# A change to a kernel

A Trainium2 kernel in Tile for eight cores. Each change is traced through the code before it is run; then its result is given, and at the end why.

## The inputs

From the reference program:

~~~python
D_MODEL = 2048
BATCH = 1
SEQ = 256
DEPTH = 1
DEC_BATCH = 1
DEC_SEQ = 256
PAST_LEN = 128
D_MIX = D_MODEL
W_RG = D_MIX // 2
RG_BLOCKS = 4
RG_BS = W_RG // RG_BLOCKS
RG_C = 8.0
CONV_W = 4
CONV_LEFT = 2
GLA_HEADS = 4
GLA_DV = (D_MIX - W_RG) // GLA_HEADS
GLA_DK = GLA_DV // 2
GK_RANK = 16
GATE_NORM = 16.0
CHUNK = 64
D_FF = 4 * D_MODEL
EPS = 1e-6
QK_W = GLA_HEADS * GLA_DK
V_W = GLA_HEADS * GLA_DV
P_IN = 2 * W_RG + 2 * QK_W + 2 * V_W + 2 * GK_RANK
kernel_name = 'hymba_style_rglru_gla_encoder'
_drawn_inputs = setup_float32
def setup_float32(seed: int = 0) -> dict:
    key = jax.random.key(0)
    ks = jax.random.split(key, 32)
    f32 = jnp.float32
    def nrm(k, shape, scale):
        return scale * jax.random.normal(k, shape, f32)
    def gain(k, n):
        return 1.0 + 0.05 * jax.random.normal(k, (DEPTH, n), f32)
    def lam(k):
        u = jax.random.uniform(k, (DEPTH, W_RG), f32, 0.9, 0.999)
        sg = u ** (1.0 / RG_C)
        return jnp.log(sg) - jnp.log1p(-sg)
    return {
        'x_prompt': jax.random.normal(ks[0], (BATCH, SEQ, D_MODEL), f32),
        'x_sample': jax.random.normal(ks[1], (DEC_BATCH, DEC_SEQ, D_MODEL), f32),
        'norm_mix_pre': gain(ks[2], D_MODEL),
        'w_in': nrm(ks[3], (DEPTH, D_MODEL, P_IN), D_MODEL ** -0.5),
        'rg_conv_w': nrm(ks[4], (DEPTH, CONV_W, W_RG), CONV_W ** -0.5),
        'rg_conv_b': nrm(ks[5], (DEPTH, W_RG), 0.02),
        'rg_a_w_fwd': nrm(ks[6], (DEPTH, RG_BLOCKS, RG_BS, RG_BS), RG_BS ** -0.5),
        'rg_a_b_fwd': nrm(ks[7], (DEPTH, W_RG), 0.02),
        'rg_i_w_fwd': nrm(ks[8], (DEPTH, RG_BLOCKS, RG_BS, RG_BS), RG_BS ** -0.5),
        'rg_i_b_fwd': nrm(ks[9], (DEPTH, W_RG), 0.02),
        'rg_lambda_fwd': lam(ks[10]),
        'rg_a_w_bwd': nrm(ks[11], (DEPTH, RG_BLOCKS, RG_BS, RG_BS), RG_BS ** -0.5),
        'rg_a_b_bwd': nrm(ks[12], (DEPTH, W_RG), 0.02),
        'rg_i_w_bwd': nrm(ks[13], (DEPTH, RG_BLOCKS, RG_BS, RG_BS), RG_BS ** -0.5),
        'rg_i_b_bwd': nrm(ks[14], (DEPTH, W_RG), 0.02),
        'rg_lambda_bwd': lam(ks[15]),
        'gla_gk_w_fwd': nrm(ks[16], (DEPTH, GK_RANK, QK_W), GK_RANK ** -0.5),
        'gla_gk_b_fwd': nrm(ks[17], (DEPTH, QK_W), 0.1),
        'gla_gk_w_bwd': nrm(ks[18], (DEPTH, GK_RANK, QK_W), GK_RANK ** -0.5),
        'gla_gk_b_bwd': nrm(ks[19], (DEPTH, QK_W), 0.1),
        'gla_norm': gain(ks[20], GLA_DV),
        'w_out': nrm(ks[21], (DEPTH, D_MIX, D_MODEL), D_MIX ** -0.5),
        'norm_mix_post': gain(ks[22], D_MODEL),
        'norm_ffn_pre': gain(ks[23], D_MODEL),
        'w_up': nrm(ks[24], (DEPTH, D_MODEL, D_FF), D_MODEL ** -0.5),
        'w_down': nrm(ks[25], (DEPTH, D_FF, D_MODEL), D_FF ** -0.5),
        'norm_ffn_post': gain(ks[26], D_MODEL),
    }
def setup_float32(seed=0):
    import zlib
    import numpy as np
    out = dict(_drawn_inputs(seed))
    spreads = {}
    factors = {'rg_a_b_fwd': 40.523,
     'rg_i_b_fwd': 23.885,
     'rg_a_b_bwd': 42.371,
     'rg_i_b_bwd': 21.993,
     'gla_gk_b_fwd': 3.536,
     'gla_gk_b_bwd': 3.623}
    for name, (base, spread) in spreads.items():
        noise = np.random.default_rng([zlib.crc32(name.encode()), seed]).standard_normal(out[name].shape)
        drawn = base * np.exp(spread * noise) if base else spread * noise
        out[name] = __import__('jax').numpy.asarray(drawn.astype(out[name].dtype))
    for name, factor in factors.items():
        out[name] = (out[name] * factor).astype(out[name].dtype)
    return out
def setup_inputs():
    return {k: jnp.asarray(v).astype(jnp.bfloat16) for k, v in setup_float32(0).items()}
~~~

## The kernel

This version passes the check below. Parts that the changes do not touch are left out, as marked.

~~~python
import ml_dtypes
import numpy as np
import concourse.bass as bass
from concourse import mybir
F32 = mybir.dt.float32
BF = mybir.dt.bfloat16
ACT = mybir.ActivationFunctionType
OP = mybir.AluOpType
G8 = [list(range(8))]
D = 2048
EPS = 1e-6
NB = ("core_a", "core_b")
ALL = ("core_a", "core_b", "hbm")
def input_shard_spec():
    s = {
        "rg_conv_w": (None, None, NB),
        "rg_conv_b": (None, NB),
        "gla_gk_w_fwd": (None, None, NB),
        "gla_gk_w_bwd": (None, None, NB),
        "gla_gk_b_fwd": (None, NB),
        "gla_gk_b_bwd": (None, NB),
        "w_up": (None, None, ALL),
# ... lines 23 to 32 left out
    ident = np.eye(128, dtype=np.float32)
# ... lines 34 to 51 left out
def kernel(tc, ins, outs):
    nc = tc.nc
    V, S, P, T, Q = nc.vector, nc.scalar, nc.gpsimd, nc.tensor, nc.sync
    pid = nc.partition_id()
# ... lines 56 to 58 left out
    xs = [ins["x_prompt"], ins["x_sample"]]
    cm_d = nc.inline_tensor(_consts(), name="c_cm")
    ET = mybir.EngineType
    with tc.sbuf_pool(name="sb", bufs=1) as pool, tc.sbuf_pool(name="wk", bufs=2) as wk, \
# ... lines 63 to 65 left out
        def sb(shape, dt, name, tag=None):
            return pool.tile(shape, dt, name=name, tag=tag or name)
        def mm_tile():
            return pm.tile([128, 512], F32, name="mm")
# ... lines 70 to 72 left out
        def prow_load(ap, n):
            nonlocal r0
            prm_ops.append((r0, n, ap))
            r0 += n
            return r0 - n
        def rows(nm):
            return ins[nm][0].rearrange("(m c) -> m c", c=128)
# ... lines 80 to 91 left out
        P.dma_start(out=idt[:], in_=cm_d[:, 0:128])
        cmb = sb([128, 844], BF, "cmb")
        ident, maskX, maskY = idt[:], cmb[:, 128:256], cmb[:, 256:320]
        Z, ZA = cmb[:, 320:456], cmb[:, 456:588]
        w_in = ins["w_in"][0].rearrange("(k p) c -> p k c", p=128)
        def win(off, n, name, eng=Q, split=1):
            t = sb([128, 16, n], BF, name)
            for i in range(split):
                ks = slice(i * 16 // split, (i + 1) * 16 // split)
                eng.dma_start(out=t[:, ks], in_=w_in[:, ks, off])
            return t
# ... lines 103 to 106 left out
        P.dma_start(out=prow[:], in_=ins["norm_mix_pre"][0].rearrange("(r c) -> r c", c=128))
        P.dma_start(out=gkw[0:16, 0, :], in_=ins["gla_gk_w_fwd"][0])
        P.dma_start(out=gkw[16:32, 1, :], in_=ins["gla_gk_w_bwd"][0])
        for i, (a, n, ap) in enumerate(prm_ops):
            (S if i < 3 else P).dma_start(out=prm_r[a // 12][a % 12:a % 12 + n, :], in_=ap)
        rgw = [sb([128, 2, 256], BF, "rgw%d" % i) for i in range(4)]
        def load_rgw(i):
            nm = "rg_%s_w_%s" % (("a", "i")[i % 2], ("fwd", "bwd")[i // 2])
            Q.dma_start(out=rgw[i][:], in_=ins[nm][0, 0].rearrange("(k p) c -> p k c", p=128))
        x_sb = sb([128, 2, D], BF, "x_sb")
        def load_x(s):
            for a in range(2):
                Q.dma_start(out=x_sb[:, a, :], in_=xs[s][0, a * 128:(a + 1) * 128, :], cond=(s_id == s))
        load_x(0)
        load_x(1)
        w_rx = win(bass.ds(n256, 256), 256, "w_rx", S, 2)
        prow2 = sb([18, 128], BF, "prow2")
        Q.dma_start(out=prow2[0:16, :], in_=rows("norm_ffn_pre"))
        Q.dma_start(out=prow2[16:18, :], in_=rows("gla_norm"))
        w_qk = sb([128, 2, 16, 128], BF, "w_q")
        Q.dma_start(out=w_qk[:, 0], in_=w_in[:, :, bass.ds(n128 + 2048, 128)])
        for i in range(4):
            load_rgw(i)
        w_gt = win(bass.ds(n256 + 1024, 256), 256, "w_gt", Q, 2)
        Q.dma_start(out=w_qk[:, 1], in_=w_in[:, :, bass.ds(n128 + 2560, 128)])
        w_q, w_k = w_qk[:, 0], w_qk[:, 1]
        w_g = win(bass.ds(n256 + 4096, 256), 256, "w_g")
        w_v = win(bass.ds(n256 + 3072, 256), 256, "w_v")
        Q.dma_start(out=cmb[:, 128:844], in_=cm_d[:, 128:844])
        wpost = sb([128, 512], BF, "wpost")
        def load_wpost(j):
            Q.dma_start(out=wpost[j::4], in_=ins["norm_mix_post"][0:1, j * 512:(j + 1) * 512].to_broadcast([32, 512]))
        wfin = sb([128, 256], BF, "wfin")
        def load_wfin(j):
            Q.dma_start(out=wfin[j::8], in_=ins["norm_ffn_post"][0:1, j * 256:(j + 1) * 256].to_broadcast([16, 256]))
        xres = sb([128, 2, 512], BF, "xres")
        for s in range(2):
            Q.dma_start(out=xres[s * 64:s * 64 + 64, :, :],
                        in_=xs[s][0, bass.ds(pid * 32, 32), :].rearrange("(h t) (j f) -> (t j) h f", h=2, j=4))
            load_wpost(2 * s)
            load_wpost(2 * s + 1)
        w_o = sb([128, 4, D], BF, "w_o")
        wod = ins["w_out"][0]
        for h in range(2):
            Q.dma_start(out=w_o[:, 2 * h:2 * h + 2, :],
                        in_=wod[bass.ds(n256 + 1024 * h, 256), :].rearrange("(k p) c -> p k c", p=128))
        w_u = sb([128, 16, 1024], BF, "w_u")
        wud = ins["w_up"][0].rearrange("(k p) c -> p k c", p=128)
        def load_wu(eng, c):
            eng.dma_start(out=w_u[:, :, c * 256:(c + 1) * 256], in_=wud[:, :, c * 256:(c + 1) * 256])
        for c in range(2):
            load_wu(Q, c)
            for j in range(4):
                load_wfin(4 * c + j)
        epsb = sb([128, 1], F32, "epsb")
        V.memset(epsb[:], EPS)
        oneb = sb([128, 1], F32, "oneb")
        V.memset(oneb[:], 16.0 + 2.0 ** -19)
        dum = sb([128, 1], F32, "dum")
        S.activation(dum[:], epsb[:], ACT.Abs_reciprocal_sqrt)
        onesf = sb([128, 128], F32, "onesf")
        V.memset(onesf[:], 1.0)
# ... lines 169 to 172 left out
        PC = sb([128, 2, 257], F32, "PC")
# ... lines 174 to 176 left out
        V.memset(xp[:, :, 258:259], 0.0)
        warm = wk.tile([128, D], BF, name="part")
        V.memset(warm[:, 0:512], 0.0)
        pw = mm_tile()
        def warm_up(n):
            for _ in range(n):
                T.matmul(pw[:], warm[:, 0:128], warm[:, 0:512], start=True, stop=True)
        warm_up(4)
        identf = sb([128, 128], F32, "identf")
        V.tensor_copy(identf[:], ident)
        wpT = sb([128, 16], F32, "wpT")
        t0 = ps.tile([128, 16], BF, name="small")
        T.transpose(t0[:], prow[:], ident[0:16, 0:16])
        V.tensor_copy(wpT[:], t0[:])
        warm_up(4)
        xT = sb([128, 16, 256], BF, "xT")
        ss = sb([128, 4], F32, "ss")
        tps = [pm.tile([128, 4, 2, 128], BF, name="mm") for _ in range(4)]
        pl = pt.tile([32, 256], F32, name="tp")
        def squares(a, i):
            junk = wk.tile([128, D], BF, name="part")
            S.activation(junk[:, 0:1024], x_sb[:, a, i * 1024:(i + 1) * 1024], ACT.Square,
                         accum_out=ss[:, 2 * i + a:2 * i + a + 1])
        for a in range(2):
            ts = slice(a * 128, (a + 1) * 128)
            for g in range(4):
                for k in range(4):
                    kk = g * 4 + k
                    T.transpose(tps[g][:, k, a, :], x_sb[:, a, kk * 128:(kk + 1) * 128], ident)
                if g == 3:
                    for k in range(4):
                        kk = g * 4 + k
                        S.activation(xT[:, kk, ts], tps[g][:, k, a, :], ACT.Copy, scale=wpT[:, kk:kk + 1])
                else:
                    V.tensor_tensor(xT[:, g * 4:g * 4 + 4, ts], tps[g][:, :, a, :],
                                    wpT[:, g * 4:g * 4 + 4].unsqueeze(2).to_broadcast([128, 4, 128]), OP.mult)
            if a == 0:
                squares(0, 0)
        for a in range(2):
            ts = slice(a * 128, (a + 1) * 128)
            for k in range(16):
                T.matmul(pl[:, ts], w_lr[:, k, :], xT[:, k, ts], start=(k == 0), stop=(k == 15))
        squares(0, 1)
        squares(1, 0)
        junk = wk.tile([128, D], BF, name="part")
        xh = x_sb[:, 1, 1024:2048]
        V.tensor_tensor_reduce(junk[:, 0:1024], xh, xh, 1.0, 0.0, OP.mult, OP.add, ss[:, 3:4])
        V.tensor_tensor(ss[:, 0:2], ss[:, 0:2], ss[:, 2:4], OP.add)
        rt = sb([128, 2], F32, "rt")
        S.activation(rt[:], ss[:, 0:2], ACT.Abs_reciprocal_sqrt, bias=epsb[:], scale=1.0 / D)
        S.activation(dum[:], epsb[:], ACT.Exp)
        def proj(w, m0, m, ps_out):
            for k in range(16):
                T.matmul(ps_out, w[:, k, m0:m0 + m], xT[:, k, :], start=(k == 0), stop=(k == 15))
        def half(m):
            return slice(m * 256, (m + 1) * 256)
        px = [mm_tile() for _ in range(2)]
        prm = sb([128, 24], F32, "prm")
        def prm_load(i):
            t1 = ps.tile([128, 12], BF, name="small")
            T.transpose(t1[:], prm_r[i][:], ident[0:12, 0:12])
            V.tensor_copy(prm[:, i * 12:i * 12 + 12], t1[:])
        prm_load(0)
        dg = sb([128, 2, 128], F32, "dg")
        rbp = ps.tile([128, 256], F32, name="small")
        for a in range(2):
            V.tensor_scalar(dg[:, a, :], identf[:], rt[:, a:a + 1], None, OP.mult)
        cdg = sb([128, 8, 128], BF, "cdg")
        for i in range(8):
            V.tensor_scalar(cdg[:, i, :], ident, prm[:, i_cw + i:i_cw + i + 1], None, OP.mult)
        for kb in range(2):
            for m in range(2):
                for k in range(kb * 8, kb * 8 + 8):
                    T.matmul(px[m][:, 0:256], w_rx[:, k, m * 128:(m + 1) * 128], xT[:, k, :], start=(k == 0), stop=(k == 15))
                if kb == 1 and m == 0:
                    for a in range(2):
                        T.matmul(rbp[:, a * 128:(a + 1) * 128], onesf[:], dg[:, a, :], start=True, stop=True)
                    rb = sb([128, 256], F32, "rb")
                    V.tensor_copy(rb[:], rbp[:])
# ... lines 256 to 281 left out
        qk = sb([128, 2, 256], F32, "qk")
# ... lines 283 to 290 left out
        Rr = sb([128, 2, 2, 128], F32, "Rr")
# ... lines 292 to 328 left out
        EF = [EF_t[:, i] for i in range(2)]
        FF = [sb([128, 2, 256], BF, "FF%d" % i) for i in range(2)]
        FX = [[sb([128, 128], BF, "FX%d%d" % (i, d)) for d in range(2)] for i in range(2)]
# ... lines 332 to 334 left out
        def factors(i, eng):
            eng.tensor_tensor(FF[i][:], qk[:, i, :].unsqueeze(1).to_broadcast([128, 2, 256]), EF[i], OP.mult)
            for d in range(2):
                blk = 1 - d if i == 0 else d
                eng.tensor_scalar(FX[i][d][:], FF[i][:, d, blk * 128:blk * 128 + 128], cx[:, d, blk:blk + 1], None, OP.mult)
# ... lines 340 to 360 left out
        bsum8 = sb([128, 128], F32, "bsum8")
        V.tensor_copy(bsum8[:], cmb[:, 716:844])
        prm2 = sb([128, 18], F32, "prm2")
        t2_ = ps.tile([128, 18], BF, name="small")
        T.transpose(t2_[:], prow2[:], ident[0:18, 0:18])
        V.tensor_copy(prm2[:], t2_[:])
        wfT = prm2[:, 0:16]
# ... lines 368 to 374 left out
        A = [sb([128, 256], BF, "A%d" % j) for j in range(2)]
        mm = lambda o, l, r: T.matmul(o, l, r, start=True, stop=True)
        def scores(blk):
            qF, kF, qB, kB = [FF[i][:, d, blk * 128:(blk + 1) * 128] for d, i in ((0, 0), (0, 1), (1, 0), (1, 1))]
            pa = pt.tile([128, 192], F32, name="tp")
# ... lines 380 to 384 left out
            t2 = wk.tile([128, 64], BF, name="t2")
# ... lines 386 to 392 left out
        def vproj(a, n=1):
            w = 256 // n
            for i in range(n):
                pv = mm_tile()
                for k in range(16):
                    T.matmul(pv[:, 0:w], xT[:, k, a * 128:(a + 1) * 128], w_v[:, k, i * w:(i + 1) * w],
                             start=(k == 0), stop=(k == 15))
                S.activation(vt[:, a, i * w:(i + 1) * w], pv[:, 0:w], ACT.Copy, scale=rt[:, a:a + 1])
        us = {}
        def rg_u(d, m):
            c = d * 2 + m
            us[d, m] = wk.tile([128, 256], F32, name="u_", bufs=4)
            P.tensor_tensor(us[d, m][:], ix_t[:, c], rs_t[:, c], OP.mult)
        def rg_scan(m):
            for d in range(2):
                u, a_ = us[d, m], a_t[:, d * 2 + m]
                if d == 0:
                    V.tensor_tensor_scan(u[:], a_, u[:], 0.0, OP.mult, OP.add)
                else:
                    V.tensor_tensor_scan(u[:, ::-1], a_[:, ::-1], u[:, ::-1], 0.0, OP.mult, OP.add)
            hm = wk.tile([128, 256], F32, name="hsum")
            V.tensor_tensor(hm[:], us[0, m][:], us[1, m][:], OP.add)
            return hm
        mixT = sb([128, 4, 2, 8, 16], BF, "mixT")
        def tok(ap):
            return ap.rearrange("p (s h t) -> p s h t", s=8, h=2)
        def mix(i):
            return mixT[:, i, :, :, :].rearrange("p h s t -> p s h t")
# ... lines 421 to 436 left out
        po_t = [mm_tile(), pt.tile([128, 256], F32, name="tp")]
        pcsA = [mm_tile() for _ in range(4)] + [pt.tile([128, 256], F32, name="tp")]
        def wout(pcs, h, ks, c):
            lo, hi = ((0, 512), (512, 1024), (1024, 1536), (1536, 1792), (1792, 2048))[c]
            for k in ks:
                T.matmul(pcs[c][:, 0:hi - lo], mixT[:, k, h, :, :].rearrange("p s t -> p (s t)"),
                         w_o[:, k, lo:hi], start=(k == 0), stop=(k == 3))
# ... lines 444 to 452 left out
        pss = ps.tile([128, 256], F32, name="small")
        for m in range(2):
            T.matmul(pss[:], onesb[:], osq[:, m, :], start=(m == 0), stop=(m == 1))
        ro = sb([128, 256], F32, "ro")
        S.activation(ro[:], pss[:], ACT.Abs_reciprocal_sqrt, scale=1.0 / 256, bias=epsb[:])
        for c in range(5):
            wout(pcsA, 0, (1,), c)
# ... lines 460 to 462 left out
        for m in range(2):
            V.tensor_tensor(mix(2 + m), tok(og[:, m, :]), tok(ro[:]), OP.mult)
        w_d = [sb([128, 8, 512], BF, "w_d%d" % c, tag=("w_gt", "w_g", "w_v", "xT")[c]) for c in range(4)]
        wdd = ins["w_down"][0].rearrange("(k p) c -> p k c", p=128)
        def load_wd(eng, c):
            eng.dma_start(out=w_d[c][:], in_=wdd[:, :, c * 512:(c + 1) * 512])
        x1 = sb([128, 4, 256], F32, "x1")
        e2 = sb([128, 4], F32, "e2")
        hall = [sb([128, 4096], BF, "hall%d" % h, tag=("hall0", "rg_all")[h]) for h in range(2)]
        rcvm_t = sb([128, 2, D], BF, "rcvm", tag="w_q")
        uT = sb([128, 8, 2, 256], BF, "uT", tag="x_sb")
        def evac(i, out, in_):
            if i % 2:
                S.copy(out, in_)
            else:
                V.tensor_copy(out, in_)
        def a2a(cc, rcv, part, sem):
            return cc.remote_dma_broadcast_einops(rcv, part, remote_sem=sem,
                                                  rearrange="R (S t) f -> S (R t) f", sizes={"t": 16})
        pieces = ((0, 1), (1, 1), (2, 2))
        def hpiece(h, i):
            q0, nq = pieces[i]
            return hall[h][:, q0 * 1024:(q0 + nq) * 1024].rearrange("p (r f) -> p r f", r=8)
        def keep_warm(n, rhs):
            pw = mm_tile()
            for _ in range(n):
                T.matmul(pw[:], ident, rhs, start=True, stop=True)
        with tc.collective(replica_groups=G8, shared_outs=[rcvm_t[:], hall[0][:], hall[1][:]], sems=11) as cc:
            sems = list(cc.sems)
            pmx = {}
            def mid_sel(h, js):
                if h not in pmx:
                    pmx[h] = [pt.tile([128, 256], F32, name="tp") for _ in range(2)]
                for j in js:
                    for i in range(2):
                        T.matmul(pmx[h][i][:], ZA[:, 3 - j:131 - j], rcvm_t[:, h, j * 512 + i * 256:j * 512 + i * 256 + 256],
                                 start=(j == 0), stop=(j == 3))
            def finish_mid(h):
                s1 = wk.tile([128, 2], F32, name="s1m")
                jk = wk.tile([128, 512], BF, name="jk")
                tm = wk.tile([128, 512], F32, name="tm")
                for i in range(2):
                    S.activation(jk[:, half(i)], pmx[h][i][:], ACT.Square, accum_out=s1[:, i:i + 1])
                    V.tensor_tensor(tm[:, half(i)], pmx[h][i][:], wpost[:, half(i)], OP.mult)
                yield
                pst = ps.tile([128, 1], F32, name="small")
                for i in range(2):
                    T.matmul(pst[:], bsum[:], s1[:, i:i + 1], start=(i == 0), stop=(i == 1))
                r1 = wk.tile([128, 1], F32, name="r1")
                S.activation(r1[:], pst[:], ACT.Abs_reciprocal_sqrt, scale=1.0 / D, bias=epsb[:])
                x1b = wk.tile([128, 512], BF, name="x1b")
                hT = sb([128, 4, 4, 32], BF, "hT%d" % h)
                incs = []
                def xpart(i):
                    q0, nq = pieces[i]
                    cs = slice(q0 * 128, (q0 + nq) * 128)
                    V.scalar_tensor_tensor(x1b[:, cs], tm[:, cs], r1[:], xres[:, h, cs], OP.mult, OP.add)
                xpart(0)
                xpart(1)
                yield
                for i, (q0, nq) in enumerate(pieces):
                    tp = pt.tile([128, 2, 128], BF, name="tp")
                    for q in range(nq):
                        T.transpose(tp[:, q, :], x1b[:, (q0 + q) * 128:(q0 + q + 1) * 128], ident)
                    V.tensor_tensor(hT[:, q0:q0 + nq].rearrange("p q j s -> p q j s"),
                                    tp[:, 0:nq].rearrange("p q (s j) -> p q j s", j=4),
                                    wfT.rearrange("p (j q) -> p q j", j=4)[:, q0:q0 + nq].unsqueeze(3)
                                    .to_broadcast([128, nq, 4, 32]), OP.mult)
                    incs.append(cc.remote_dma_broadcast_einops(
                        hpiece(h, i), hT[:, q0:q0 + nq].rearrange("p q j s -> p (q j s)"),
                        remote_sem=sems[5 + 3 * h + i], repeat="R p f -> S p R f"))
                    if i == 0:
                        xpart(2)
                    yield
                x1h = sb([128, 512], F32, "x1h%d" % h, tag=("qk", "Rr")[h])
                V.scalar_tensor_tensor(x1h[:], tm[:], r1[:], xres[:, h, :], OP.mult, OP.add)
                for s in range(2):
                    for c in range(2):
                        Q.dma_start(out=x1[c::2, h * 2 + s, :], in_=x1h[s * 64:s * 64 + 64, c * 256:(c + 1) * 256])
                yield
                for i in range(3):
                    cc.wait_inc(sems[5 + 3 * h + i], incs[i], acquire=[hpiece(h, i)])
                yield
            def stat_mid():
                s2 = wk.tile([128, 4], F32, name="s2")
                jk = wk.tile([128, 512], BF, name="jk")
                for b in range(4):
                    S.activation(jk[:, 0:256], x1[:, b, :], ACT.Square, accum_out=s2[:, b:b + 1])
                    if b == 1:
                        yield
                yield
                pst2 = ps.tile([128, 4], F32, name="small")
                T.matmul(pst2[:], bsum8[:], s2[:], start=True, stop=True)
                ms = wk.tile([128, 4], F32, name="ms")
                V.tensor_scalar(ms[:], pst2[:], 1.0 / D, EPS, OP.mult, OP.add)
                V.tensor_tensor(ms[:], ms[:], ms[:], OP.mult)
                V.tensor_scalar(e2[:], ms[:], EPS, None, OP.mult)
            fin0 = finish_mid(0)
            part = wk.tile([128, D], BF, name="part")
            incA = []
            cutsA = ((0, 512), (512, 1024), (1024, 1536), (1536, 2048))
            for c in range(5):
                wout(pcsA, 0, (2, 3), c)
                lo, hi = ((0, 512), (512, 1024), (1024, 1536), (1536, 1792), (1792, 2048))[c]
                evac((0, 1, 0, 0, 1)[c], part[:, lo:hi], pcsA[c][:, 0:hi - lo])
                if c != 3:
                    i = len(incA)
                    cs = slice(*cutsA[i])
                    incA.append(a2a(cc, rcvm_t[:, 0, cs], part[:, cs], sems[i]))
            for i in range(4):
                cc.wait_inc(sems[i], incA[i], acquire=[rcvm_t[:, 0, cutsA[i][0]:cutsA[i][1]]])
            partB = wk.tile([128, D], BF, name="part")
            def fillB():
                for c in range(4):
                    pcs = mm_tile()
                    for k in range(4):
                        T.matmul(pcs[:], mixT[:, k, 1, :, :].rearrange("p s t -> p (s t)"),
                                 w_o[:, k, c * 512:(c + 1) * 512], start=(k == 0), stop=(k == 3))
                        if k == 3:
                            evac(0 if c == 0 else 1, partB[:, c * 512:(c + 1) * 512], pcs[:])
                        yield
            fB = fillB()
            def fill(n):
                k = 0
                for _ in fB:
                    k += 1
                    if k == n:
                        return
                keep_warm(n - k, w_o[:, 0, 0:512])
            fill(6)
            mid_sel(0, (0, 1))
            mid_sel(0, (2, 3))
            next(fin0)
            fill(3)
            next(fin0)
            fill(2)
            next(fin0)
            fill(2)
            next(fin0)
            fill(3)
            next(fin0)
            incB = a2a(cc, rcvm_t[:, 1], partB[:], sems[4])
            load_wu(P, 2)
            load_wu(P, 3)
            next(fin0)
            cc.wait_inc(sems[4], incB, acquire=[rcvm_t[:, 1]])
            next(fin0, None)
            def up(pu, h, f, i):
                q0, nq = pieces[i]
                hp = hpiece(h, i)
                for q in range(nq):
                    for j in range(4):
                        T.matmul(pu[:, 0:256], w_u[:, j * 4 + q0 + q, f * 128:(f + 1) * 128],
                                 hp[:, :, q * 128 + j * 32:q * 128 + j * 32 + 32].rearrange("p r (s t) -> p s r t", s=2),
                                 start=(q0 + q + j == 0), stop=(q0 + q + j == 6))
            def up_out(pu, h, f):
                rl = wk.tile([128, 256], F32, name="rl")
                S.activation(rl, pu[:, 0:256], ACT.Relu)
                V.tensor_tensor(uT[:, f, h, :], rl, rl, OP.mult)
            fin1 = finish_mid(1)
            stm = stat_mid()
            pus = [mm_tile() for _ in range(4)]
            fill(3)
            for i in range(2):
                for f in range(4):
                    up(pus[f], 0, f, i)
            mid_sel(1, range(4))
            next(fin1)
            for f in range(4):
                up(pus[f], 0, f, 2)
                up_out(pus[f], 0, f)
                next(fin1)
            next(fin1)
            next(fin1)
            for c in range(4):
                load_wd(P, c)
            for h in range(2):
                if h == 1:
                    next(fin1, None)
                for f in range(4 if h == 0 else 0, 8):
                    pu = mm_tile()
                    for i in range(3):
                        up(pu, h, f, i)
                    up_out(pu, h, f)
                    if h == 1 and f > 4:
                        next(stm, None)
        rcvd_t = [sb([128, 2, D], BF, "rcvd%d" % h, tag=("w_rx", "w_q")[h]) for h in range(2)]
        yall = sb([128, 4, 8, 256], BF, "yall", tag="w_o")
        with tc.collective(replica_groups=G8, shared_outs=[rcvd_t[0][:], rcvd_t[1][:], yall[:]], sems=13) as cc:
            sems = list(cc.sems)
            waits = {}
            pfs = {}
            outd = [outs[i][0].rearrange("(r h t) (j f) -> h (t j) r f", h=2, t=16, j=8) for i in range(2)]
            def down(h, s, hooks):
                part = wk.tile([128, D], BF, name="part")
                b = h * 2 + s
                last = b == 3
                rcv = rcvd_t[h][:, s]
                waits[b] = []
                cuts = ((0, 512), (512, 1024), (1024, 1536), (1536, 1792), (1792, 2048)) if last else \
                    ((0, 512), (512, 1024), (1024, 1536), (1536, 2048))
                sent = 0
                for c, (lo, hi) in enumerate(cuts):
                    pd = mm_tile()
                    for k in range(8):
                        T.matmul(pd[:, 0:hi - lo], uT[:, k, h, s * 128:(s + 1) * 128],
                                 w_d[lo // 512][:, k, lo % 512:lo % 512 + hi - lo], start=(k == 0), stop=(k == 7))
                        if k == 6:
                            for fn in hooks.get(c + 0.5, ()):
                                fn()
                    evac((0, 1, 1, 0, 1)[c] if last else c, part[:, lo:hi], pd[:, 0:hi - lo])
                    if last and c in (1, 3, 4):
                        sem = sems[3 + (1, 3, 4).index(c)]
                        cs = slice(sent, hi)
                        waits[b].append((sem, a2a(cc, rcv[:, cs], part[:, cs], sem), rcv[:, cs]))
                        sent = hi
                    elif not last and c == 3:
                        rv = rcv.rearrange("p (r f) -> p r f", r=8)
                        waits[b].append((sems[b], cc.remote_dma_broadcast_einops(
                            rv, part[:], remote_sem=sems[b],
                            rearrange="R (S t) (j f) -> S (t j) R f", sizes={"t": 16, "j": 8}), rcv))
                    for fn in hooks.get(c, ()):
                        fn()
            def reduce_(b):
                for sem, n_, ap in waits[b]:
                    cc.wait_inc(sem, n_, acquire=[ap])
                rcv = rcvd_t[b // 2][:, b % 2]
                if b == 3:
                    pf = pt.tile([128, 256], F32, name="tp")
                    for j in range(8):
                        T.matmul(pf[:], Z[:, 7 - j:135 - j], rcv[:, j * 256:(j + 1) * 256], start=(j == 0), stop=(j == 7))
                        if j == 3:
                            keep_warm(3, w_d[0][:, 0, :])
                    f_ = pf[:]
                else:
                    ta, tb = [wk.tile([128, 512], F32, name="tm") for _ in range(2)]
                    V.tensor_tensor(ta[:], rcv[:, 0:512], rcv[:, 512:1024], OP.add)
                    V.tensor_tensor(tb[:], rcv[:, 1024:1536], rcv[:, 1536:2048], OP.add)
                    V.tensor_tensor(ta[:], ta[:], tb[:], OP.add)
                    fs = wk.tile([128, 256], F32, name="rl")
                    V.tensor_tensor(fs[:], ta[:, 0:256], ta[:, 256:512], OP.add)
                    f_ = fs[:]
                s1 = wk.tile([128, 1], F32, name="s1")
                jk = wk.tile([128, 512], BF, name="jk")
                S.activation(jk[:, 0:256], f_, ACT.Square, accum_out=s1[:])
                tmf = wk.tile([128, 256], F32, name="tmf")
                V.tensor_tensor(tmf[:], f_, wfin[:], OP.mult)
                pfs[b] = s1, tmf
            def norm(b):
                s1, tmf = pfs[b]
                pst = ps.tile([128, 1], F32, name="small")
                T.matmul(pst[:], bsum8[:], s1[:], start=True, stop=True)
                r1 = wk.tile([128, 1], F32, name="r1")
                S.activation(r1[:], pst[:], ACT.Abs_reciprocal_sqrt, scale=1.0 / D, bias=e2[:, b:b + 1])
                y = wk.tile([128, 256], BF, name="y")
                V.scalar_tensor_tensor(y[:], tmf[:], r1[:], x1[:, b, :], OP.mult, OP.add)
                pfs[b] = y
            def send(b):
                y = pfs[b]
                n_ = 4 if b == 3 else 1
                pfs[b] = []
                for i in range(n_):
                    rw = slice(i * 128 // n_, (i + 1) * 128 // n_)
                    dst = yall[rw, b]
                    pfs[b].append((sems[6 + b + i], cc.remote_dma_broadcast_einops(
                        dst, y[rw, :], remote_sem=sems[6 + b + i], repeat="R p f -> S p R f"), dst, rw))
            def store(b, engs=(Q, S)):
                for i, (sem, n_, dst, rw) in enumerate(pfs[b]):
                    cc.wait_inc(sem, n_, acquire=[dst])
                    engs[i % 2].dma_start(out=outd[b % 2][b // 2][rw], in_=dst)
            L = lambda fn, b: (lambda: fn(b))
# ... lines 734 to 745 left out
~~~

## The check

Each version is built for the chip and then run in the instruction-level simulator with its race detector on. The run must end, and the outputs must be finite and agree with the reference within bounds. A version can fail by a data race, a semaphore race, a deadlock, NaN or inf, wrong values, a read of memory that it has not written, or a refusal by the build. The simulator fills memory that was never written with NaN and refuses most reads of bytes that still belong to an earlier tile. Tile gives a tile its slot at its first write; tiles of one tag take their slots in the order in which the code first writes them, while other ready work may be reordered; a deadlock over slots is found when the kernel is built.

## Change 1, to the kernel above

~~~diff
--- before.py
+++ after.py
@@ -139,10 +139,16 @@
         wfin = sb([128, 256], BF, "wfin")
         def load_wfin(j):
             Q.dma_start(out=wfin[j::8], in_=ins["norm_ffn_post"][0:1, j * 256:(j + 1) * 256].to_broadcast([16, 256]))
-        xres = sb([128, 2, 512], BF, "xres")
+        wpost8 = sb([128, 256], BF, "wpost8")
+        def load_wpost8(j):
+            Q.dma_start(out=wpost8[j::8], in_=ins["norm_mix_post"][0:1, j * 256:(j + 1) * 256].to_broadcast([16, 256]))
+        xres = sb([128, 512], BF, "xres")
+        xres8 = sb([128, 2, 256], BF, "xres8")
         for s in range(2):
-            Q.dma_start(out=xres[s * 64:s * 64 + 64, :, :],
-                        in_=xs[s][0, bass.ds(pid * 32, 32), :].rearrange("(h t) (j f) -> (t j) h f", h=2, j=4))
+            Q.dma_start(out=xres[s * 64:s * 64 + 64, :],
+                        in_=xs[s][0, bass.ds(pid * 32, 16), :].rearrange("t (j f) -> (t j) f", j=4))
+            Q.dma_start(out=xres8[:, s, :],
+                        in_=xs[s][0, bass.ds(pid * 32 + 16, 16), :].rearrange("t (j f) -> (t j) f", j=8))
             load_wpost(2 * s)
             load_wpost(2 * s + 1)
         w_o = sb([128, 4, D], BF, "w_o")
@@ -150,6 +156,8 @@
         for h in range(2):
             Q.dma_start(out=w_o[:, 2 * h:2 * h + 2, :],
                         in_=wod[bass.ds(n256 + 1024 * h, 256), :].rearrange("(k p) c -> p k c", p=128))
+            for j in range(4):
+                load_wpost8(4 * h + j)
         w_u = sb([128, 16, 1024], BF, "w_u")
         wud = ins["w_up"][0].rearrange("(k p) c -> p k c", p=128)
         def load_wu(eng, c):
@@ -177,7 +185,7 @@
         V.memset(xp[:, :, 258:259], 0.0)
         warm = wk.tile([128, D], BF, name="part")
         V.memset(warm[:, 0:512], 0.0)
-        pw = mm_tile()
+        pw = pt.tile([128, 512], F32, name="tp")
         def warm_up(n):
             for _ in range(n):
                 T.matmul(pw[:], warm[:, 0:128], warm[:, 0:512], start=True, stop=True)
@@ -191,7 +199,6 @@
         warm_up(4)
         xT = sb([128, 16, 256], BF, "xT")
         ss = sb([128, 4], F32, "ss")
-        tps = [pm.tile([128, 4, 2, 128], BF, name="mm") for _ in range(4)]
         pl = pt.tile([32, 256], F32, name="tp")
         def squares(a, i):
             junk = wk.tile([128, D], BF, name="part")
@@ -199,28 +206,27 @@
                          accum_out=ss[:, 2 * i + a:2 * i + a + 1])
         for a in range(2):
             ts = slice(a * 128, (a + 1) * 128)
-            for g in range(4):
-                for k in range(4):
-                    kk = g * 4 + k
-                    T.transpose(tps[g][:, k, a, :], x_sb[:, a, kk * 128:(kk + 1) * 128], ident)
-                if g == 3:
-                    for k in range(4):
-                        kk = g * 4 + k
-                        S.activation(xT[:, kk, ts], tps[g][:, k, a, :], ACT.Copy, scale=wpT[:, kk:kk + 1])
+            for k0, n, E in (((0, 4, V), (4, 4, V), (8, 4, V), (12, 4, S)),
+                             ((0, 4, V), (4, 4, V), (8, 4, S), (12, 2, V), (14, 2, S)))[a]:
+                tps = pm.tile([128, 4, 128], BF, name="mm")
+                for k in range(n):
+                    T.transpose(tps[:, k, :], x_sb[:, a, (k0 + k) * 128:(k0 + k + 1) * 128], ident)
+                if E is S:
+                    for k in range(n):
+                        S.activation(xT[:, k0 + k, ts], tps[:, k, :], ACT.Copy, scale=wpT[:, k0 + k:k0 + k + 1])
                 else:
-                    V.tensor_tensor(xT[:, g * 4:g * 4 + 4, ts], tps[g][:, :, a, :],
-                                    wpT[:, g * 4:g * 4 + 4].unsqueeze(2).to_broadcast([128, 4, 128]), OP.mult)
-            if a == 0:
-                squares(0, 0)
+                    V.tensor_tensor(xT[:, k0:k0 + n, ts], tps[:, 0:n, :],
+                                    wpT[:, k0:k0 + n].unsqueeze(2).to_broadcast([128, n, 128]), OP.mult)
         for a in range(2):
             ts = slice(a * 128, (a + 1) * 128)
             for k in range(16):
                 T.matmul(pl[:, ts], w_lr[:, k, :], xT[:, k, ts], start=(k == 0), stop=(k == 15))
-        squares(0, 1)
-        squares(1, 0)
+        for a in range(2):
+            squares(a, 0)
         junk = wk.tile([128, D], BF, name="part")
-        xh = x_sb[:, 1, 1024:2048]
-        V.tensor_tensor_reduce(junk[:, 0:1024], xh, xh, 1.0, 0.0, OP.mult, OP.add, ss[:, 3:4])
+        for a in range(2):
+            xh = x_sb[:, a, 1024:2048]
+            V.tensor_tensor_reduce(junk[:, 0:1024], xh, xh, 1.0, 0.0, OP.mult, OP.add, ss[:, 2 + a:3 + a])
         V.tensor_tensor(ss[:, 0:2], ss[:, 0:2], ss[:, 2:4], OP.add)
         rt = sb([128, 2], F32, "rt")
         S.activation(rt[:], ss[:, 0:2], ACT.Abs_reciprocal_sqrt, bias=epsb[:], scale=1.0 / D)
@@ -480,30 +486,37 @@
             return cc.remote_dma_broadcast_einops(rcv, part, remote_sem=sem,
                                                   rearrange="R (S t) f -> S (R t) f", sizes={"t": 16})
         pieces = ((0, 1), (1, 1), (2, 2))
-        def hpiece(h, i):
+        def a2a8(cc, rcv, part, sem):
+            return cc.remote_dma_broadcast_einops(
+                rcv.rearrange("p (r f) -> p r f", r=8), part, remote_sem=sem,
+                rearrange="R (S t) (j f) -> S (t j) R f", sizes={"t": 16, "j": 8})
+        def hpieceB(q):
+            return hall[1][:, q * 2048:(q + 1) * 2048].rearrange("p (r f) -> p r f", r=8)
+        def hpiece(i):
             q0, nq = pieces[i]
-            return hall[h][:, q0 * 1024:(q0 + nq) * 1024].rearrange("p (r f) -> p r f", r=8)
+            return hall[0][:, q0 * 1024:(q0 + nq) * 1024].rearrange("p (r f) -> p r f", r=8)
         def keep_warm(n, rhs):
             pw = mm_tile()
             for _ in range(n):
                 T.matmul(pw[:], ident, rhs, start=True, stop=True)
-        with tc.collective(replica_groups=G8, shared_outs=[rcvm_t[:], hall[0][:], hall[1][:]], sems=11) as cc:
+        with tc.collective(replica_groups=G8, shared_outs=[rcvm_t[:], hall[0][:], hall[1][:]], sems=10) as cc:
             sems = list(cc.sems)
-            pmx = {}
-            def mid_sel(h, js):
-                if h not in pmx:
-                    pmx[h] = [pt.tile([128, 256], F32, name="tp") for _ in range(2)]
+            pmx = []
+            def mid_sel(js):
+                if not pmx:
+                    pmx[:] = [pt.tile([128, 256], F32, name="tp") for _ in range(2)]
                 for j in js:
                     for i in range(2):
-                        T.matmul(pmx[h][i][:], ZA[:, 3 - j:131 - j], rcvm_t[:, h, j * 512 + i * 256:j * 512 + i * 256 + 256],
+                        T.matmul(pmx[i][:], ZA[:, 3 - j:131 - j], rcvm_t[:, 0, j * 512 + i * 256:j * 512 + i * 256 + 256],
                                  start=(j == 0), stop=(j == 3))
-            def finish_mid(h):
+            def finish_mid():
                 s1 = wk.tile([128, 2], F32, name="s1m")
                 jk = wk.tile([128, 512], BF, name="jk")
                 tm = wk.tile([128, 512], F32, name="tm")
+                S.activation(jk[:, half(0)], pmx[0][:], ACT.Square, accum_out=s1[:, 0:1])
+                V.tensor_tensor_reduce(jk[:, half(1)], pmx[1][:], pmx[1][:], 1.0, 0.0, OP.mult, OP.add, s1[:, 1:2])
                 for i in range(2):
-                    S.activation(jk[:, half(i)], pmx[h][i][:], ACT.Square, accum_out=s1[:, i:i + 1])
-                    V.tensor_tensor(tm[:, half(i)], pmx[h][i][:], wpost[:, half(i)], OP.mult)
+                    V.tensor_tensor(tm[:, half(i)], pmx[i][:], wpost[:, half(i)], OP.mult)
                 yield
                 pst = ps.tile([128, 1], F32, name="small")
                 for i in range(2):
@@ -511,12 +524,12 @@
                 r1 = wk.tile([128, 1], F32, name="r1")
                 S.activation(r1[:], pst[:], ACT.Abs_reciprocal_sqrt, scale=1.0 / D, bias=epsb[:])
                 x1b = wk.tile([128, 512], BF, name="x1b")
-                hT = sb([128, 4, 4, 32], BF, "hT%d" % h)
+                hT = sb([128, 4, 4, 32], BF, "hT0")
                 incs = []
                 def xpart(i):
                     q0, nq = pieces[i]
                     cs = slice(q0 * 128, (q0 + nq) * 128)
-                    V.scalar_tensor_tensor(x1b[:, cs], tm[:, cs], r1[:], xres[:, h, cs], OP.mult, OP.add)
+                    V.scalar_tensor_tensor(x1b[:, cs], tm[:, cs], r1[:], xres[:, cs], OP.mult, OP.add)
                 xpart(0)
                 xpart(1)
                 yield
@@ -529,19 +542,57 @@
                                     wfT.rearrange("p (j q) -> p q j", j=4)[:, q0:q0 + nq].unsqueeze(3)
                                     .to_broadcast([128, nq, 4, 32]), OP.mult)
                     incs.append(cc.remote_dma_broadcast_einops(
-                        hpiece(h, i), hT[:, q0:q0 + nq].rearrange("p q j s -> p (q j s)"),
-                        remote_sem=sems[5 + 3 * h + i], repeat="R p f -> S p R f"))
+                        hpiece(i), hT[:, q0:q0 + nq].rearrange("p q j s -> p (q j s)"),
+                        remote_sem=sems[5 + i], repeat="R p f -> S p R f"))
                     if i == 0:
                         xpart(2)
                     yield
-                x1h = sb([128, 512], F32, "x1h%d" % h, tag=("qk", "Rr")[h])
-                V.scalar_tensor_tensor(x1h[:], tm[:], r1[:], xres[:, h, :], OP.mult, OP.add)
+                x1h = sb([128, 512], F32, "x1h0", tag="qk")
+                V.scalar_tensor_tensor(x1h[:], tm[:], r1[:], xres[:], OP.mult, OP.add)
                 for s in range(2):
                     for c in range(2):
-                        Q.dma_start(out=x1[c::2, h * 2 + s, :], in_=x1h[s * 64:s * 64 + 64, c * 256:(c + 1) * 256])
+                        Q.dma_start(out=x1[c::2, s, :], in_=x1h[s * 64:s * 64 + 64, c * 256:(c + 1) * 256])
                 yield
                 for i in range(3):
-                    cc.wait_inc(sems[5 + 3 * h + i], incs[i], acquire=[hpiece(h, i)])
+                    cc.wait_inc(sems[5 + i], incs[i], acquire=[hpiece(i)])
+                yield
+            def finish_midB():
+                rcv = rcvm_t[:, 1]
+                ta, tb = [wk.tile([128, 512], F32, name="tm") for _ in range(2)]
+                V.tensor_tensor(ta[:], rcv[:, 0:512], rcv[:, 512:1024], OP.add)
+                V.tensor_tensor(tb[:], rcv[:, 1024:1536], rcv[:, 1536:2048], OP.add)
+                V.tensor_tensor(ta[:], ta[:], tb[:], OP.add)
+                s1 = wk.tile([128, 2], F32, name="s1m")
+                jk = wk.tile([128, 512], BF, name="jk")
+                for s in range(2):
+                    S.activation(jk[:, half(s)], ta[:, half(s)], ACT.Square, accum_out=s1[:, s:s + 1])
+                V.tensor_tensor(tb[:].rearrange("p (s f) -> p s f", s=2), ta[:].rearrange("p (s f) -> p s f", s=2),
+                                wpost8[:].unsqueeze(1).to_broadcast([128, 2, 256]), OP.mult)
+                yield
+                pst = ps.tile([128, 2], F32, name="small")
+                T.matmul(pst[:], bsum8[:], s1[:], start=True, stop=True)
+                r1 = wk.tile([128, 2], F32, name="r1m")
+                S.activation(r1[:], pst[:], ACT.Abs_reciprocal_sqrt, scale=1.0 / D, bias=epsb[:])
+                x1b = wk.tile([128, 512], BF, name="x1b")
+                for s in range(2):
+                    V.scalar_tensor_tensor(x1[:, 2 + s, :], tb[:, half(s)], r1[:, s:s + 1], xres8[:, s, :], OP.mult, OP.add)
+                    S.copy(x1b[:, half(s)], x1[:, 2 + s, :])
+                yield
+                hT = sb([128, 2, 8, 2, 16], BF, "hT1")
+                incs = []
+                for q in range(2):
+                    tp = pt.tile([128, 2, 128], BF, name="tp")
+                    for s in range(2):
+                        T.transpose(tp[:, s, :], x1b[:, s * 256 + q * 128:s * 256 + q * 128 + 128], ident)
+                    V.tensor_tensor(hT[:, q], tp[:].rearrange("p s (t j) -> p j s t", j=8),
+                                    wfT.rearrange("p (j q) -> p q j", j=8)[:, q].unsqueeze(2).unsqueeze(3)
+                                    .to_broadcast([128, 8, 2, 16]), OP.mult)
+                    incs.append(cc.remote_dma_broadcast_einops(
+                        hpieceB(q), hT[:, q].rearrange("p j s t -> p (j s t)"),
+                        remote_sem=sems[8 + q], repeat="R p f -> S p R f"))
+                    yield
+                for q in range(2):
+                    cc.wait_inc(sems[8 + q], incs[q], acquire=[hpieceB(q)])
                 yield
             def stat_mid():
                 s2 = wk.tile([128, 4], F32, name="s2")
@@ -557,7 +608,7 @@
                 V.tensor_scalar(ms[:], pst2[:], 1.0 / D, EPS, OP.mult, OP.add)
                 V.tensor_tensor(ms[:], ms[:], ms[:], OP.mult)
                 V.tensor_scalar(e2[:], ms[:], EPS, None, OP.mult)
-            fin0 = finish_mid(0)
+            fin0 = finish_mid()
             part = wk.tile([128, D], BF, name="part")
             incA = []
             cutsA = ((0, 512), (512, 1024), (1024, 1536), (1536, 2048))
@@ -590,8 +641,8 @@
                         return
                 keep_warm(n - k, w_o[:, 0, 0:512])
             fill(6)
-            mid_sel(0, (0, 1))
-            mid_sel(0, (2, 3))
+            mid_sel((0, 1))
+            mid_sel((2, 3))
             next(fin0)
             fill(3)
             next(fin0)
@@ -601,51 +652,61 @@
             next(fin0)
             fill(3)
             next(fin0)
-            incB = a2a(cc, rcvm_t[:, 1], partB[:], sems[4])
+            incB = a2a8(cc, rcvm_t[:, 1], partB[:], sems[4])
             load_wu(P, 2)
             load_wu(P, 3)
             next(fin0)
             cc.wait_inc(sems[4], incB, acquire=[rcvm_t[:, 1]])
             next(fin0, None)
-            def up(pu, h, f, i):
+            def up(pu, f, i):
                 q0, nq = pieces[i]
-                hp = hpiece(h, i)
+                hp = hpiece(i)
                 for q in range(nq):
                     for j in range(4):
                         T.matmul(pu[:, 0:256], w_u[:, j * 4 + q0 + q, f * 128:(f + 1) * 128],
                                  hp[:, :, q * 128 + j * 32:q * 128 + j * 32 + 32].rearrange("p r (s t) -> p s r t", s=2),
                                  start=(q0 + q + j == 0), stop=(q0 + q + j == 6))
+            def upB(pu, f):
+                for q in range(2):
+                    for j in range(8):
+                        T.matmul(pu[:, 0:256], w_u[:, j * 2 + q, f * 128:(f + 1) * 128],
+                                 hpieceB(q)[:, :, j * 32:j * 32 + 32].rearrange("p r (s t) -> p s r t", s=2),
+                                 start=(q + j == 0), stop=(q + j == 8))
             def up_out(pu, h, f):
                 rl = wk.tile([128, 256], F32, name="rl")
                 S.activation(rl, pu[:, 0:256], ACT.Relu)
                 V.tensor_tensor(uT[:, f, h, :], rl, rl, OP.mult)
-            fin1 = finish_mid(1)
+            fin1 = finish_midB()
             stm = stat_mid()
             pus = [mm_tile() for _ in range(4)]
             fill(3)
             for i in range(2):
                 for f in range(4):
-                    up(pus[f], 0, f, i)
-            mid_sel(1, range(4))
+                    up(pus[f], f, i)
             next(fin1)
-            for f in range(4):
-                up(pus[f], 0, f, 2)
-                up_out(pus[f], 0, f)
-                next(fin1)
-            next(fin1)
-            next(fin1)
-            for c in range(4):
-                load_wd(P, c)
-            for h in range(2):
-                if h == 1:
-                    next(fin1, None)
-                for f in range(4 if h == 0 else 0, 8):
+            for f in range(8):
+                if f < 4:
+                    pu = pus[f]
+                    up(pu, f, 2)
+                else:
                     pu = mm_tile()
                     for i in range(3):
-                        up(pu, h, f, i)
-                    up_out(pu, h, f)
-                    if h == 1 and f > 4:
-                        next(stm, None)
+                        up(pu, f, i)
+                up_out(pu, 0, f)
+                if f == 2:
+                    next(fin1)
+                if f == 4:
+                    next(fin1)
+                    next(fin1)
+                    for c in range(4):
+                        load_wd(P, c)
+            next(fin1)
+            for f in range(8):
+                pu = mm_tile()
+                upB(pu, f)
+                up_out(pu, 1, f)
+                if f > 4:
+                    next(stm, None)
         rcvd_t = [sb([128, 2, D], BF, "rcvd%d" % h, tag=("w_rx", "w_q")[h]) for h in range(2)]
         yall = sb([128, 4, 8, 256], BF, "yall", tag="w_o")
         with tc.collective(replica_groups=G8, shared_outs=[rcvd_t[0][:], rcvd_t[1][:], yall[:]], sems=13) as cc:
@@ -677,10 +738,7 @@
                         waits[b].append((sem, a2a(cc, rcv[:, cs], part[:, cs], sem), rcv[:, cs]))
                         sent = hi
                     elif not last and c == 3:
-                        rv = rcv.rearrange("p (r f) -> p r f", r=8)
-                        waits[b].append((sems[b], cc.remote_dma_broadcast_einops(
-                            rv, part[:], remote_sem=sems[b],
-                            rearrange="R (S t) (j f) -> S (t j) R f", sizes={"t": 16, "j": 8}), rcv))
+                        waits[b].append((sems[b], a2a8(cc, rcv, part[:], sems[b]), rcv))
                     for fn in hooks.get(c, ()):
                         fn()
             def reduce_(b):
~~~

### Trace

1. Hunks in order.
 - `xres` becomes `[128, 512]`. `xres8 [128,2,256]` and `wpost8 [128,256]` with their DMAs are new, and the `load_wpost8` calls sit in the `w_o` loop.
 - The warm-up `pw` moves from tag `mm` to tag `tp`.
 - The four long-lived `tps` become nine short `mm` tiles, and the `squares` work is split differently between S and V.
 - `a2a8`, `hpieceB` and `hpiece(i)` are introduced, and sems go from 11 to 10.
 - `mid_sel` and `finish_mid` serve half 0 only, and one square moves to V.
 - `finish_midB` is new, as is `upB`. The `next(fin1)` schedule is rewritten, and `down` reuses `a2a8`.

2. Loads. Does `xres` hold half 0? Rows `pid*32 .. +16` as `(t j)` with j=4 give 64 partitions per s, which matches `xres[s*64:s*64+64]`. `xres8` takes rows `pid*32+16 .. +16` with j=8, so partition t*8+j. `load_wpost8(4 * h + j)` covers j=0..7, each filling partitions j, j+8, ..., so all 128 are written. With `wpost8`, `xres8` and `xres` the space changes by 512 + 1024 - 1024 bytes, which is small; the total cannot be formed.

3. Front end. Could moving `pw` to `tp` block `pl`? Both shown `warm_up(4)` calls precede the first write of `pl`, so `pw` is free for release; the pool depths are left out. The `mm` tiles: a=0 takes four groups of n=4, at k0 0, 4, 8, 12. For a=1 the groups are 4, 4, 4, 2, 2, at k0 0, 4, 8, 12, 14, so chunks 0..15 are covered in both passes. Each tile is 4*128*2 = 1024 bytes, within one bank, and its reader follows directly, so a rotation cannot wait on a later tile. `tps[:, 0:n, :]` reads only transposed columns.

4. Row sums. `squares(0,0)` and `squares(1,0)` write `ss` columns 0 and 1; the V reductions write 2 and 3 from `x_sb[:, a, 1024:2048]`, both SBUF inputs. All four are written before `ss[:, 0:2] + ss[:, 2:4]`. The `part` tag holds warm, junk, junk, junk in order, each dead before its slot returns.

5. `finish_mid`, first stage. The old line was `S.activation(jk[:, half(i)], pmx[h][i][:], ACT.Square, ...)` for both halves. The new one for half 1 is `V.tensor_tensor_reduce(jk[:, half(1)], pmx[1][:], pmx[1][:], 1.0, 0.0, OP.mult, OP.add, s1[:, 1:2])`. Where does `pmx[1]` live? `pmx[:] = [pt.tile([128, 256], F32, name="tp") for _ in range(2)]`, and T.matmul writes it, so it is PSUM. Both tensor inputs of one VectorE instruction are therefore in PSUM. The Trainium skill's PSUM page allows a VectorE instruction at most one tensor input from PSUM; given two, the second is read as zeros, with no error on the chip. The exceptions named (pointer scalars, match-value pairs) do not cover this instruction. The neighbouring `V.tensor_tensor(tm..., pmx[i][:], wpost[...])` has one PSUM input and is legal.

6. Consequence of step 5. A builder that checks operand placement refuses the kernel. If it does not and the second input reads zero, `s1[:, 1]` is 0 on every partition, the summed square in `pst` loses half the features, and `r1` is about 1.41 times too large for half 0 of the tokens; those values would be finite and wrong. Only a simulator that reads both inputs faithfully would let it through.

7. `fin0` counts. Yields: squares, xpart, three pieces, x1h, waits, seven in all. Calls: five among the fills, one after `load_wu(P, 3)`, one `next(fin0, None)`, seven. Fills before `incB` are 6+3+2+2+3 = 16, and `fillB` has 4*4 = 16 yields with each evac before its yield, so `partB` is fully written.

8. Receive layout in `finish_midB`. `a2a8` puts rank R at columns R*256, partition t*8+j. `ta` columns 0:256 become r0+r2+r4+r6, columns 256:512 become r1+r3+r5+r7. This is right if the sequence is the rank's parity. `s_id` and `_consts` are left out, so this cannot be closed from the printed lines.

9. Rest of `finish_midB`. `tb` is rewritten only after the add that reads it, on V, and Tile orders that pair. Tag `tm` has two slots: fin0's `tm` is last read by `x1h`, issued before `ta` and `tb`. `bsum8` is written before the collective and sums groups of eight, as `norm` also uses it. `x1[:, 2 + s, :]` has partition t*8+j, agreeing with `x1[c::2, s, :]`, where 2*j4+c = j.

10. Transposes and `upB`. `tp` as `p j s t` is [128,8,2,16], and `wfT` as `(j q)` gives chunk 2j+q, matching `w_u[:, j * 2 + q]`. hT column j*32+s*16+t matches `j * 32:j * 32 + 32` split by s=2. `start` is true at (0,0) only; `stop` at q+j=8 occurs only at (1,7).

11. `fin1` has five yields: stats, x1b, two sends, waits. Calls: one before the loop, one at f=2, two at f=4, one after the loop; so `wait_inc` on sems 8 and 9 is issued before `upB`. Semaphores 0-3, 4, 5-7 and 8-9 make exactly 10, each with one use. `wait_inc(sems[4], ...)` precedes `fin1`'s first read of `rcvm_t[:, 1]`. `load_wd` at f=4 writes slots of `w_gt`, `w_g`, `w_v` and `xT`, whose shown reads lie earlier. `stm` is advanced at f=5,6,7, which finishes it after two yields.

12. Weighing. Layouts, counts, slots and semaphores close, apart from the rank parity in step 8. One fault stands on every schedule: the VectorE reduction with `pmx[1][:]` given twice from PSUM. Refusal by the build would come first; wrong values are second if the build stays silent. The forecast is a refusal over that operand pair, with a pass possible if neither build nor simulator enforces the rule.

Verdict before the run: the build refuses it (chance of passing: 36 in 100).

### Result

The version was refused by the build.

~~~text
AssertionError: custom_op TENSOR_TENSOR_REDUCE: in0 and in1 are both PSUM; copy one to SBUF first
~~~

## Trying a fix

Step 5 found this fault: in `finish_mid` the TENSOR_TENSOR_REDUCE has `pmx[1][:]` as both `in0` and `in1`, both in PSUM. The ScalarE `Square` activation takes one input, so half 1 returns to it without a staging copy. The other reductions, over `x_sb`, read SBUF.

~~~diff
--- before.py
+++ after.py
@@ -514,7 +514,6 @@
                 jk = wk.tile([128, 512], BF, name="jk")
                 tm = wk.tile([128, 512], F32, name="tm")
-                S.activation(jk[:, half(0)], pmx[0][:], ACT.Square, accum_out=s1[:, 0:1])
-                V.tensor_tensor_reduce(jk[:, half(1)], pmx[1][:], pmx[1][:], 1.0, 0.0, OP.mult, OP.add, s1[:, 1:2])
                 for i in range(2):
+                    S.activation(jk[:, half(i)], pmx[i][:], ACT.Square, accum_out=s1[:, i:i + 1])
                     V.tensor_tensor(tm[:, half(i)], pmx[i][:], wpost[:, half(i)], OP.mult)
                 yield
~~~

Both squares now read one PSUM input each and write their own columns of `s1`, as in the version that passed, so the refusal goes. No tile, semaphore or byte is added. The refusal stopped the build early, so the rank parity behind `ta` in `finish_midB`, the depth of the `tp` pool and the SBUF total remain untested. The layouts and yield counts close on the printed lines, so a pass is the likelier outcome. Chance of passing: 80 in 100.

The patched version passed the check.

The run confirms that the build accepts the patched version and that the rest of the change passes in the simulator, race detector included; it was not run on a chip. The patch cures the fault. It gives up one part of the change, the move of one square of `finish_mid` to VectorE; both squares run on ScalarE again. No printed line needs the same mend.

## Why change 1 failed

The deciding rule stands in the Trainium skill's PSUM page: a VectorE instruction may take at most one tensor input from PSUM. Naming one tile twice does not make it one input, because each operand is read as an input of its own. Before the change, ScalarE took both squares through activations with one tensor input each, so the rule never came into play.

On a chip. The build refuses this version, so no program exists and nothing reaches a chip.

The trace in hindsight. Step 5 decided it, by following `pmx[1]` from `pt.tile` to `T.matmul` and counting the PSUM inputs of the reduction. Step 6 named refusal first, and step 12 ranked it first. Step 6's alternative of a zero second input was not run. Recounted: `fin0` has seven yields and seven calls, the fills before `incB` give 16, `finish_midB` has five yields and five calls, and sems 0 to 9 make ten. Step 8 left the order of sequences in `finish_midB` open because `s_id` and `_consts` are left out. The patched version keeps that code and passes, so the simulator settles that doubt. No second fault showed.

To carry over. When an elementwise square or reduction moves from a ScalarE activation to a two-input VectorE instruction, check where both inputs live: the same PSUM tile given twice counts as two PSUM inputs and is refused.
